# A change to a kernel

A Trainium2 kernel in Tile for eight cores. Each change is traced through the code before it is run; then its result is given, and at the end why.

## The inputs

From the reference program:

~~~python
D_MODEL = 1024
BATCH = 1
SEQ = 1024
DEPTH = 1
CHUNK = 64
POOL_WIDTH = 512
POOL_WINDOWS = (2, 4, 8, 16)
POOL_GROUPS = len(POOL_WINDOWS)
POOL_GROUP_DIM = POOL_WIDTH // POOL_GROUPS
HEAD_DIM = 64
N_Q_HEADS = 8
N_KV_HEADS = 2
GQA_GROUP = N_Q_HEADS // N_KV_HEADS
WINDOW = 128
WINDOW_CHUNKS = WINDOW // CHUNK
ROPE_THETA = 500000.0
ROT_DIM = HEAD_DIM // 4
Q_WIDTH = N_Q_HEADS * HEAD_DIM
KV_WIDTH = N_KV_HEADS * HEAD_DIM
IN_WIDTH = POOL_WIDTH + Q_WIDTH + 2 * KV_WIDTH + 2 * D_MODEL
SPLITS = (POOL_WIDTH,
          POOL_WIDTH + Q_WIDTH,
          POOL_WIDTH + Q_WIDTH + KV_WIDTH,
          POOL_WIDTH + Q_WIDTH + 2 * KV_WIDTH,
          POOL_WIDTH + Q_WIDTH + 2 * KV_WIDTH + D_MODEL)
PEER_HEADS = 8
PEER_QDIM = 256
PEER_HALF = PEER_QDIM // 2
N_KEYS = 128
N_EXPERTS = N_KEYS * N_KEYS
PEER_TOPK = 16
PEER_BLOCK = 128
EPS = 1e-6
kernel_name = "chunk_causal_pool_swa_peer_hybrid"
_drawn_inputs = setup_float32
def setup_float32(seed: int = 0) -> dict:
    key = jax.random.key(0)
    ks = jax.random.split(key, 17)
    f32 = jnp.float32
    n = lambda k, shape: jax.random.normal(k, shape, f32)
    return {
        "x": n(ks[0], (BATCH, SEQ, D_MODEL)),
        "g_mix": 1.0 + 0.02 * n(ks[1], (DEPTH, D_MODEL)),
        "w_in": n(ks[2], (DEPTH, D_MODEL, IN_WIDTH)) * D_MODEL ** -0.5,
        "w_pool_grp": n(ks[3], (DEPTH, POOL_GROUPS, POOL_GROUP_DIM, POOL_GROUP_DIM)) * POOL_GROUP_DIM ** -0.5,
        "pool_scale": 1.0 + 0.02 * n(ks[4], (DEPTH, POOL_WIDTH)),
        "attn_sinks": 0.5 * n(ks[5], (DEPTH, N_Q_HEADS)),
        "w_branch_pool": n(ks[6], (DEPTH, POOL_WIDTH, D_MODEL)) * POOL_WIDTH ** -0.5,
        "w_branch_attn": n(ks[7], (DEPTH, Q_WIDTH, D_MODEL)) * Q_WIDTH ** -0.5,
        "w_out": n(ks[8], (DEPTH, D_MODEL, D_MODEL)) * D_MODEL ** -0.5,
        "g_ffn": 1.0 + 0.02 * n(ks[9], (DEPTH, D_MODEL)),
        "w_peer_q": n(ks[10], (DEPTH, D_MODEL, PEER_HEADS * PEER_QDIM)) * D_MODEL ** -0.5,
        "peer_keys_1": n(ks[11], (DEPTH, N_KEYS, PEER_HALF)) * PEER_HALF ** -0.5,
        "peer_keys_2": n(ks[12], (DEPTH, N_KEYS, PEER_HALF)) * PEER_HALF ** -0.5,
        "expert_down": n(ks[13], (DEPTH, N_EXPERTS, D_MODEL)) * D_MODEL ** -0.5,
        "expert_up": n(ks[14], (DEPTH, N_EXPERTS, D_MODEL)) * PEER_HEADS ** -0.5,
        "g_final": 1.0 + 0.02 * n(ks[15], (D_MODEL,)),
    }
def setup_float32(seed=0):
    import zlib
    import numpy as np
    out = dict(_drawn_inputs(seed))
    spreads = {}
    factors = {'g_mix': 2.83, 'pool_scale': 9.47, 'attn_sinks': 64.0, 'g_final': 23.536, 'g_ffn': 22.391}
    for name, (base, spread) in spreads.items():
        noise = np.random.default_rng([zlib.crc32(name.encode()), seed]).standard_normal(out[name].shape)
        drawn = base * np.exp(spread * noise) if base else spread * noise
        out[name] = __import__('jax').numpy.asarray(drawn.astype(out[name].dtype))
    for name, factor in factors.items():
        out[name] = (out[name] * factor).astype(out[name].dtype)
    return out
def setup_inputs():
    return {k: jnp.asarray(v).astype(jnp.bfloat16) for k, v in setup_float32(0).items()}
~~~

## The kernel

This version passes the check below. Parts that the changes do not touch are left out, as marked.

~~~python
import numpy as np
import ml_dtypes
import concourse.bass as bass
import concourse.tile as tile
from concourse import mybir
BF = mybir.dt.bfloat16
F32 = mybir.dt.float32
I32 = mybir.dt.int32
ACTF = mybir.ActivationFunctionType
ALU = mybir.AluOpType
AX = mybir.AxisListType
CORES = ("core_a", "core_b", "hbm")
GROUPS = [list(range(8))]
CAND = [(0, 1, 16), (1, 2, 8), (2, 3, 5), (3, 4, 4), (4, 5, 3), (5, 8, 2), (8, 16, 1)]
NCAND = sum((a1 - a0) * nb for a0, a1, nb in CAND)
def input_shard_spec():
# ... lines 17 to 22 stand in the diff
    pos = np.arange(1024, dtype=np.float32)
    inv = (np.float32(500000.0) ** (-np.arange(0, 16, 2, dtype=np.float32) / np.float32(16))).astype(np.float32)
    ang = pos[:, None] * inv[None, :]
    c, s = np.cos(ang), np.sin(ang)
    rope = np.zeros((1088, 32), np.float32)
    rope[64:, 0:8] = c
    rope[64:, 8:16] = c
    rope[64:, 16:24] = -s
    rope[64:, 24:32] = s
    mask = np.zeros((8, 64), np.float32)
    mask[0] = -1e30
    band = np.zeros((2, 128, 4, 128), np.float32)
    bandh = np.zeros((2, 64, 4, 128), np.float32)
    for v in range(2):
        for g, w in enumerate((2, 4, 8, 16)):
# ... lines 38 to 45 left out
    sel = np.zeros((128, 2, 32), np.float32)
    for r in range(8):
        for a in range(16):
            for h in range(2):
                sel[r * 16 + a, h, h * 16 + a] = 1.0
    cslot = np.zeros((128, NCAND), np.int32)
    k = 0
    for a0, a1, nb in CAND:
        for a in range(a0, a1):
            for b in range(nb):
                cslot[:, k] = a * 16 + b
                k += 1
    return rope, mask.astype(bf), band.astype(bf), bandh.astype(bf), sel.astype(bf), cslot
class _Mem:
# ... lines 60 to 62 left out
    def tile(self, shape, dtype, name, at=None):
        n = int(np.prod(shape[1:])) * (2 if dtype == BF else 4)
        n = (n + 31) // 32 * 32
        if at is None:
            for r in self.free:
                if r[1] - r[0] >= n:
                    off = r[0]
                    r[0] += n
                    break
            else:
                raise ValueError(f"no room for {name}: {n}")
        else:
            off = int(at * 1024)
        return self.pool.tile(shape, dtype, name=name, offset=off)
def kernel(tc, ins, outs):
# ... lines 78 to 83 left out
    sel_d = nc.inline_tensor(sel_np, name="sel_tab")
    cslot_d = nc.inline_tensor(cslot_np, name="cslot_tab")
    idb_d = nc.inline_tensor(np.eye(128, dtype=np.float32).astype(ml_dtypes.bfloat16), name="idb_tab")
    idf_d = nc.inline_tensor(np.eye(128, dtype=np.float32), name="idf_tab")
    x_d = ins["x"][0]
    w_in = ins["w_in"][0].rearrange("(k p) n -> p k n", p=128)
    out = outs[0][0] if len(outs[0].shape) == 3 else outs[0]
    sy, ve, sc, pe, gp = nc.sync, nc.vector, nc.scalar, nc.tensor, nc.gpsimd
# ... lines 92 to 94 left out
    win0 = sy.snap((pid * 128 + 960) % 1024, min_val=0, max_val=960)
    var = sy.snap((pid + 7) // 8, min_val=0, max_val=1)
    from contextlib import ExitStack
    with ExitStack() as top:
        cp = top.enter_context(tc.tile_pool(name="const", bufs=1))
        def load(t, src, eng=sy):
            eng.dma_start(out=t, in_=src)
        tps = top.enter_context(tc.tile_pool(name="tps", bufs=2, space=bass.MemoryType.PSUM))
        ps = pps = top.enter_context(tc.tile_pool(name="ps", bufs=3, space=bass.MemoryType.PSUM))
        pb = top.enter_context(tc.tile_pool(name="pb", bufs=3, space=bass.MemoryType.PSUM))
        mp = top.enter_context(tc.tile_pool(name="mem", bufs=1))
        pp = _Mem(mp, [(132, 160)])
        pl = _Mem(mp, [(116, 132), (160, 188)])
        x_own = cp.tile([128, 1024], BF, name="x_own")
# ... lines 109 to 115 stand in the diff
        load(x_win[0:64], x_d[bass.ds(win0, 64), :])
        load(x_win[64:128], x_d[bass.ds(own0, 64), :])
        load(w_qkv[:, 2:4], w_in[:, 2:4, 512:1280])
        load(w_qkv[:, 4:6], w_in[:, 4:6, 512:1280])
        load(w_qkv[:, 6:8], w_in[:, 6:8, 512:1280])
        rope_o = pp.tile([128, 32], F32, name="rope_o")
        rope_w = pp.tile([64, 32], F32, name="rope_w")
        vecs = pp.tile([12, 128], BF, name="vecs")
        load(vecs[0:8], ins["g_mix"][0].rearrange("(k p) -> k p", p=128), gp)
        load(vecs[8:12], ins["pool_scale"][0].rearrange("(k p) -> k p", p=128), gp)
        sk_all = pp.tile([128, 8], BF, name="sk_all")
        load(sk_all[:], ins["attn_sinks"][0:1, :].to_broadcast((128, 8)), gp)
        load(rope_o[:], rope_d[bass.ds(own0 + 64, 128), :])
        load(rope_w[:], rope_d[bass.ds(own0, 64), :])
        maskr = pp.tile([128, 64], BF, name="maskr")
        load(maskr[:], mask_d[bass.ds(pid, 1), :].to_broadcast((128, 64)))
        w_p = pp.tile([128, 8, 512], BF, name="w_p", at=76)
        load(w_p[:], w_in[:, :, 0:512])
        w_gp = pp.tile([128, 8, 1024], BF, name="w_gp", at=32)
        load(w_gp[:], w_in[:, :, 1280:2304])
        w_grp = pl.tile([128, 4, 128], BF, name="w_grp")
        band = pl.tile([128, 4, 128], BF, name="band")
        bandh = pl.tile([64, 4, 128], BF, name="bandh")
        load(band[:], band_d[bass.ds(var, 1), :, :, :].rearrange("v s g t -> (v s) g t"))
        load(bandh[:], bandh_d[bass.ds(var, 1), :, :, :].rearrange("v s g t -> (v s) g t"))
        load(w_grp[:], ins["w_pool_grp"][0].rearrange("g c d -> c g d"))
        w_ga = pp.tile([128, 8, 1024], BF, name="w_ga", at=48)
        load(w_ga[:], w_in[:, :, 2304:3328])
        w_bp = pp.tile([128, 4, 1024], BF, name="w_bp", at=84)
        load(w_bp[:], ins["w_branch_pool"][0].rearrange("(g d) n -> d g n", g=4))
        w_ba = pp.tile([128, 4, 1024], BF, name="w_ba", at=92)
        wba = ins["w_branch_attn"][0].rearrange("(g j d) n -> g d j n", g=2, j=4)
        for g in range(2):
            load(w_ba[64 * g:64 * g + 64], wba[g])
        w_out = pp.tile([128, 8, 1024], BF, name="w_out", at=100)
        wo_src = ins["w_out"][0].rearrange("(k p) n -> p k n", p=128)
        for k2 in range(4):
# ... lines 153 to 177 stand in the diff
        gp.tensor_copy(iota_e[:], iota_k[:].unsqueeze(2).to_broadcast((128, 128, 16)))
        nhalf = cp.tile([128, 2], F32, name="nhalf")
        gp.memset(nhalf[:], -0.5)
        wu = cp.tile([128, 256], BF, name="wu")
        ve.memset(wu[:], 0.0)
        wu_ps = pb.tile([128, 256], F32, name="wu_ps", tag="pb")
        for _ in range(28):
            pe.matmul(wu_ps[:], lhsT=wu[:, 0:128], rhs=wu[:], start=True, stop=True)
        def rstd(r, ss, p0=0, ss2=None):
            ve.tensor_scalar(out=r, in0=ss, scalar1=1e-6 if ss2 is None else ss2, scalar2=None if ss2 is None else 1e-6,
                             op0=ALU.add, op1=ALU.bypass if ss2 is None else ALU.add)
            gp.tensor_tensor(out=r, in0=r, in1=nhalf[p0:p0 + r.shape[0], 0:r.shape[1]], op=ALU.pow)
        def mean_sq(junk, x, acc):
            sc.activation(junk, x, ACTF.Square, scale=1.0 / 32, accum_out=acc)
        junk = pl.tile([128, 1024], F32, name="junk")
        hT = pp.tile([128, 8, 192], BF, name="hT")
        gT = pp.tile([128, 12], F32, name="gT")
        tpv = tps.tile([128, 8, 128], BF, name="tp", tag="tp")
        pe.transpose(tpv[:, 0, 0:12], vecs[:], idb[0:12, 0:12])
        ve.tensor_copy(gT[:], tpv[:, 0, 0:12])
        psc = gT[:, 8:12]
        tp1 = tps.tile([128, 8, 128], BF, name="tp", tag="tp")
        for k in range(8):
            pe.transpose(tp1[:, k], x_own[:, 128 * k:128 * k + 128], idb[:])
        ve.tensor_tensor(out=hT[:, :, 64:192], in0=tp1[:], in1=gT[:, 0:8].unsqueeze(2).to_broadcast((128, 8, 128)),
                         op=ALU.mult)
        tp2 = tps.tile([128, 8, 128], BF, name="tp", tag="tp")
        for k in range(8):
            pe.transpose(tp2[:, k, 0:64], x_win[0:64, 128 * k:128 * k + 128], idb[0:64, 0:64])
        ve.tensor_tensor(out=hT[:, :, 0:64], in0=tp2[:, :, 0:64],
                         in1=gT[:, 0:8].unsqueeze(2).to_broadcast((128, 8, 64)), op=ALU.mult)
        ssx = pp.tile([128, 2], F32, name="ssx")
        r2 = pp.tile([128, 2], F32, name="r2")
        mean_sq(junk[:], x_own[:], ssx[:, 0:1])
        mean_sq(junk[:], x_win[:], ssx[:, 1:2])
        rstd(r2[:], ssx[:])
        rh = pp.tile([128, 1], F32, name="rh")
        ve.tensor_scalar(out=rh[:], in0=r2[:, 0:1], scalar1=0.5, scalar2=None, op0=ALU.mult)
        r_o, r_w = r2[:, 0:1], r2[:, 1:2]
        def mm8(ps, lo, hi, w, c0, c1):
            for k in range(8):
                pe.matmul(ps, lhsT=hT[:, k, lo:hi], rhs=w[:, k, c0:c1], start=(k == 0), stop=(k == 7))
        q_ps = pps.tile([128, 512], F32, name="q_ps", tag="ps")
        mm8(q_ps[:], 64, 192, w_qkv, 0, 512)
        kv_ps = pps.tile([128, 512], F32, name="kv_ps", tag="ps")
        mm8(kv_ps[:, 0:256], 64, 192, w_qkv, 512, 768)
        kvw_ps = pps.tile([128, 512], F32, name="kvw_ps", tag="ps")
# ... lines 225 to 230 left out
        def rope(ps, nh, n, tab, r, tag):
            a = pl.tile([n, nh, 16], F32, name="ra_" + tag)
            b = pl.tile([n, nh, 16], F32, name="rb_" + tag)
            bc = lambda lo, hi: tab[:, lo:hi].unsqueeze(1).to_broadcast((n, nh, hi - lo))
            for o, i, lo, hi in ((a[:], ps[:, :, 0:16], 0, 16), (b[:, :, 0:8], ps[:, :, 8:16], 16, 24),
                                 (b[:, :, 8:16], ps[:, :, 0:8], 24, 32)):
                ve.scalar_tensor_tensor(out=o, in0=i, scalar=r, in1=bc(lo, hi), op0=ALU.mult, op1=ALU.mult)
            return a, b
        qv = q_ps[:].rearrange("p (h d) -> p h d", d=64)
        kv = kv_ps[:, 0:128].rearrange("p (h d) -> p h d", d=64)
        kvw = kvw_ps[0:64, 0:128].rearrange("p (h d) -> p h d", d=64)
        for g in range(2):
            sc.mul(q_sb[:, :, g, 16:64], qv[:, 4 * g:4 * g + 4, 16:64], r_o)
# ... lines 244 to 248 left out
        ve.tensor_tensor(out=k_sb[:, :, 0:16], in0=a[:], in1=b[:], op=ALU.add)
        sc.mul(kw_sb[:, :, 16:64], kvw[:, :, 16:64], r_w[0:64])
        a, b = rope(kvw, 2, 64, rope_w[:], r_w[0:64], "kw")
        ve.tensor_tensor(out=kw_sb[:, :, 0:16], in0=a[:], in1=b[:], op=ALU.add)
# ... lines 253 to 256 left out
        tp3 = tps.tile([128, 8, 128], BF, name="tp", tag="tp")
# ... lines 258 to 274 left out
        for g in range(2):
            h4 = slice(4 * g, 4 * g + 4)
            s_ps = pb.tile([128, 2, 2, 128], F32, name="s_ps", tag="pb")
# ... lines 278 to 287 left out
            for bk in range(4 * g, 4 * g + 4):
                sc.activation(exps[:, bk], s_ps[:, bk // 2 % 2, bk % 2], ACTF.Exp, bias=negm[:, bk:bk + 1],
                              scale=0.125, accum_out=rs[:, bk:bk + 1])
# ... lines 291 to 305 left out
        ve.scalar_tensor_tensor(out=p_lo[:], in0=p_ps[:], scalar=r_o, in1=p_hi[:], op0=ALU.mult, op1=ALU.subtract)
        sc.mul(pw_hi[:], pw_ps[0:64], r_w[0:64])
        ve.scalar_tensor_tensor(out=pw_lo[:], in0=pw_ps[0:64], scalar=r_w[0:64], in1=pw_hi[:], op0=ALU.mult,
                                op1=ALU.subtract)
        pl_ps = pb.tile([128, 4, 128], F32, name="pl_ps", tag="pb")
        for g in range(4):
            cs = slice(128 * g, 128 * g + 128)
            pe.matmul(pl_ps[:, g], lhsT=p_hi[:, cs], rhs=band[:, g], start=True, stop=False)
            pe.matmul(pl_ps[:, g], lhsT=p_lo[:, cs], rhs=band[:, g], start=False, stop=False)
            pe.matmul(pl_ps[:, g], lhsT=pw_hi[:, cs], rhs=bandh[:, g], start=False, stop=False)
            pe.matmul(pl_ps[:, g], lhsT=pw_lo[:, cs], rhs=bandh[:, g], start=False, stop=True)
        pl_hi = pp.tile([128, 4, 128], BF, name="pl_hi")
        pl_lo = pp.tile([128, 4, 128], BF, name="pl_lo")
        sc.copy(pl_hi[:], pl_ps[:])
        ve.tensor_tensor(out=pl_lo[:], in0=pl_ps[:], in1=pl_hi[:], op=ALU.subtract)
        yg_ps = pb.tile([128, 4, 128], F32, name="yg_ps", tag="pb")
# ... lines 322 to 327 left out
        ve.tensor_tensor(out=yg[:], in0=yg_ps[:], in1=psc.unsqueeze(2).to_broadcast((128, 4, 128)), op=ALU.mult)
        sc.copy(yg_hi[:], yg[:])
        ve.tensor_tensor(out=yg_lo[:], in0=yg[:], in1=yg_hi[:], op=ALU.subtract)
        tp4 = tps.tile([128, 8, 128], BF, name="tp", tag="tp")
        for bk in range(8):
            pe.transpose(tp4[:, bk], exps[:, bk], idb[:])
        ve.tensor_copy(PT[:], tp4[:])
        a_ps = pb.tile([128, 4, 128], F32, name="a_ps", tag="pb")
# ... lines 336 to 345 left out
        for nm, w in (("gp", w_gp), ("ga", w_ga)):
            for hf in range(2):
                g_ps = pps.tile([128, 512], F32, name="g_ps", tag="ps")
                mm8(g_ps[:], 64, 192, w, 512 * hf, 512 * hf + 512)
                th[nm, hf] = pl.tile([128, 512], F32, name=f"th_{nm}{hf}")
                sc.activation(th[nm, hf][:], g_ps[:], ACTF.Tanh, scale=rh[:])
        m_sb = pl.tile([128, 1024], BF, name="m_sb")
        mT = pl.tile([128, 8, 128], BF, name="mT")
        for hf in range(2):
            cs = slice(512 * hf, 512 * hf + 512)
            yp_ps = pb.tile([128, 512], F32, name="yp_ps", tag="pb")
            for g in range(4):
                pe.matmul(yp_ps[:], lhsT=yg_hi[:, g], rhs=w_bp[:, g, cs], start=(g == 0), stop=False)
                pe.matmul(yp_ps[:], lhsT=yg_lo[:, g], rhs=w_bp[:, g, cs], start=False, stop=(g == 3))
            ya_ps = pb.tile([128, 512], F32, name="ya_ps", tag="pb")
            for g in range(4):
                pe.matmul(ya_ps[:], lhsT=aT[:, g], rhs=w_ba[:, g, cs], start=(g == 0), stop=(g == 3))
            t0, t1 = th["gp", hf], th["ga", hf]
            ve.scalar_tensor_tensor(out=t1[:], in0=t1[:], scalar=1.0, in1=ya_ps[:], op0=ALU.add, op1=ALU.mult)
            ve.scalar_tensor_tensor(out=t0[:], in0=t0[:], scalar=1.0, in1=yp_ps[:], op0=ALU.add, op1=ALU.mult)
            ve.tensor_tensor(out=m_sb[:, cs], in0=t0[:], in1=t1[:], op=ALU.add)
            tp5 = tps.tile([128, 8, 128], BF, name="tp", tag="tp")
            for k in range(4 * hf, 4 * hf + 4):
                pe.transpose(tp5[:, k], m_sb[:, 128 * k:128 * k + 128], idb[:])
            sc.copy(mT[:, 4 * hf:4 * hf + 4], tp5[:, 4 * hf:4 * hf + 4])
        x1 = cp.tile([128, 1024], F32, name="x1")
        ssf = pl.tile([128, 2], F32, name="ssf")
        r_f = cp.tile([128, 1], F32, name="r_f")
        o_pss = [pps.tile([128, 512], F32, name="o_ps", tag="ps") for _ in range(2)]
        for kh in range(2):
            for hf in range(2):
                for k in range(4 * kh, 4 * kh + 4):
                    pe.matmul(o_pss[hf][:], lhsT=mT[:, k], rhs=w_out[:, k, 512 * hf:512 * hf + 512],
# ... lines 379 to 406 stand in the diff
        Gr = [GrP[j // 2][:, j % 2] for j in range(8)]
# ... lines 408 to 462 stand in the diff
            for k in range(8):
                pe.matmul(a_ps[:], lhsT=dTs[e][:, k], rhs=hA[:, 4 * hf:4 * hf + 4, k], start=(k == 0), stop=(k == 7))
            sc.activation(acts[e // 4][:, e % 4, 4 * hf:4 * hf + 4], a_ps[:], ACTF.Gelu_apprx_tanh)
        AB = {}
        def onehot(j):
            tt = slice(16 * j, 16 * j + 16)
            A = ep.tile([128, 128, 16], BF, name=f"A{j}", at=(160, 24)[j % 2])
            B = ep.tile([128, 128, 16], BF, name=f"B{j}", at=(164, 28)[j % 2])
            bc = lambda i: slots[:, i, tt].unsqueeze(1).to_broadcast((128, 128, 16))
            ve.tensor_tensor(out=B[:], in0=iota_e[:], in1=bc(1), op=ALU.is_equal)
            ve.tensor_tensor(out=A[:], in0=iota_e[:], in1=bc(0), op=ALU.is_equal)
            ve.tensor_tensor(out=A[:], in0=A[:], in1=bc(2), op=ALU.mult)
            AB[j] = A, B, ep.tile([128, 128, 16], BF, name=f"Gs{j}", at=168 + 4 * (j % 2))
        def gmat(j, q):
            A, B, Gs = AB[j]
            g_ps = pb.tile([128, 4, 128], F32, name="gg_ps", tag="pb")
            for t in range(4):
                pe.matmul(g_ps[:, t], lhsT=B[:, :, 4 * q + t], rhs=A[:, :, 4 * q + t], start=True, stop=True)
            (sc.copy if q % 2 else ve.tensor_copy)(Gs[:, :, 4 * q:4 * q + 4].rearrange("p i t -> p t i"), g_ps[:])
# ... lines 482 to 501 stand in the diff
            na = a1 - a0
            o = cand[:, :, k0:k0 + na * nb].rearrange("p h (a b) -> p h a b", b=nb)
            i0 = vv[:, 0, :, a0:a1].unsqueeze(3).to_broadcast((128, 8, na, nb))
            i1 = vv[:, 1, :, 0:nb].unsqueeze(2).to_broadcast((128, 8, na, nb))
            ve.tensor_tensor(out=o, in0=i0, in1=i1, op=ALU.add)
            k0 += na * nb
        ve.scalar_tensor_tensor(
            out=cand[:].bitcast(I32), in0=cand[:].bitcast(I32), scalar=-256,
            in1=cslot[:].unsqueeze(1).to_broadcast((128, 8, NCAND)), op0=ALU.bitwise_and, op1=ALU.bitwise_or)
        t16 = ep.tile([128, 8, 16], F32, name="t16")
        for h in range(8):
# ... lines 513 to 528 stand in the diff
        ve.tensor_scalar(out=ab_i[:, 1], in0=tf, scalar1=15, scalar2=None, op0=ALU.bitwise_and)
        ve.tensor_copy(ab[:], ab_i[:])
        iota_a = ep.tile([128, 16, 128], BF, name="iota_a", at=176)
        gp.tensor_copy(iota_a[:], iota_k[:, 0:16].unsqueeze(2).to_broadcast((128, 16, 128)))
        eq = ep.tile([128, 2, 16, 128], BF, name="eq", at=160)
        for f in range(2):
            ve.tensor_tensor(out=eq[:, f], in0=ab[:, f].unsqueeze(1).to_broadcast((128, 16, 128)),
                             in1=iota_a[:], op=ALU.is_equal)
# ... lines 537 to 571 stand in the diff
            W = Wt[j] = ep.tile([128, 16, 8, 16], BF, name=f"W{j}", at=32 + 4 * (j % 2))
            for q in range(4):
                es_ = slice(4 * q, 4 * q + 4)
                ve.tensor_tensor(out=W[:, es_], in0=acts[q][:, :, :, 16 * j:16 * j + 16],
                                 in1=Gr[j][:, :, es_].rearrange("p r i t -> p i r t"), op=ALU.mult)
        def up_mm(j, hf, es=range(16)):
            if hf == 0:
                Yt[j] = ep.tile([128, 1024], BF, name=f"Y{j}", at=40 + 2 * (j % 2))
            cs = slice(512 * hf, 512 * hf + 512)
            if es[0] == 0:
                yps[0] = ps.tile([128, 512], F32, name="y_ps", tag="ps")
            for e in es:
                pe.matmul(yps[0][:], lhsT=Wt[j][:, e].rearrange("p r t -> p (r t)"), rhs=up[e // 4][:, e % 4, cs],
                          start=(e == 0), stop=(e == 15))
            if es[-1] != 15:
                return
            if j == 7 and hf == 1:
                sc.copy(Yt[j][:, 512:768], yps[0][:, 0:256])
# ... lines 590 to 595 stand in the diff
            elif hf == 1:
# ... lines 597 to 632 stand in the diff
            if j < 7:
# ... lines 634 to 649 stand in the diff
~~~

## The check

Each version is built for the chip and then run in the instruction-level simulator with its race detector on. The run must end, and the outputs must be finite and agree with the reference within bounds. A version can fail by a data race, a semaphore race, a deadlock, NaN or inf, wrong values, a read of memory that it has not written, or a refusal by the build. The simulator fills memory that was never written with NaN and refuses most reads of bytes that still belong to an earlier tile. Tile gives a tile its slot at its first write; tiles of one tag take their slots in the order in which the code first writes them, while other ready work may be reordered; a deadlock over slots is found when the kernel is built.

## Change 1, to the kernel above

~~~diff
--- before.py
+++ after.py
@@ -17,6 +17,7 @@
     return {
         "expert_down": (None, CORES, None),
         "expert_up": (None, CORES, None),
+        "w_peer_q": (None, None, CORES),
     }
 def _tables():
     bf = ml_dtypes.bfloat16
@@ -109,7 +110,6 @@
         x_win = pp.tile([128, 1024], BF, name="x_win")
         w_qkv = pp.tile([128, 8, 768], BF, name="w_qkv", at=64)
         idb = cp.tile([128, 128], BF, name="idb")
-        idf = cp.tile([128, 128], F32, name="idf")
         load(idb[:], idb_d[:, :], sc)
         load(w_qkv[:, 0:2], w_in[:, 0:2, 512:1280], sc)
         load(x_own[:], x_d[bass.ds(own0, 128), :])
@@ -153,25 +153,22 @@
             load(w_out[:, 2 * k2:2 * k2 + 2], wo_src[:, 2 * k2:2 * k2 + 2])
         g_ffn = pl.tile([128, 1024], BF, name="g_ffn")
         load(g_ffn[:], ins["g_ffn"][0:1, :].to_broadcast((128, 1024)))
-        load(idf[:], idf_d[:, :])
         kb = cp.tile([128, 2, 128], BF, name="kb")
-        cslot = cp.tile([128, NCAND], I32, name="cslot")
         load(kb[:, 0], ins["peer_keys_1"][0])
         load(kb[:, 1], ins["peer_keys_2"][0])
+        wq = pp.tile([128, 8, 256], BF, name="wq", at=0)
+        load(wq[:], ins["w_peer_q"][0].rearrange("(k p) n -> p k n", p=128))
+        dn = ins["expert_down"][0].rearrange("(e p) d -> p e d", p=128)
+        D = [pp.tile([128, 4, 1024], BF, name=f"D{q}", at=32 + 8 * q) for q in range(4)]
+        for q in range(2):
+            load(D[q][:], dn[:, 4 * q:4 * q + 4])
+        cslot = cp.tile([128, NCAND], I32, name="cslot")
         load(cslot[:], cslot_d[:, :])
-        wq = pp.tile([128, 8, 2048], BF, name="wq", at=0)
-        wq_src = ins["w_peer_q"][0].rearrange("(k p) n -> p k n", p=128)
-        for q4 in range(4):
-            load(wq[:, :, 512 * q4:512 * q4 + 512], wq_src[:, :, 512 * q4:512 * q4 + 512])
         sinkt = pp.tile([128, 2, 2, 2], BF, name="sinkt")
         for j2 in range(2):
             rw = slice(64 * j2, 64 * j2 + 64)
             for c in range(2):
                 gp.tensor_copy(sinkt[rw, :, c], sk_all[rw].rearrange("p (g jp j2) -> p j2 g jp", g=2, jp=2)[:, j2])
-        g_fin = cp.tile([128, 1024], BF, name="g_fin")
-        sel = cp.tile([128, 2, 32], BF, name="sel")
-        load(g_fin[:], ins["g_final"][:].unsqueeze(0).to_broadcast((128, 1024)))
-        load(sel[:], sel_d[:, :, :])
         iota_k = cp.tile([128, 128], I32, name="iota_k")
         gp.iota(iota_k[:], pattern=[[1, 128]], base=0, channel_multiplier=0)
         iota_e = cp.tile([128, 128, 16], BF, name="iota_e")
@@ -379,28 +376,23 @@
                               start=(k == 0), stop=(k == 7))
         hf32 = pl.tile([128, 1024], F32, name="hf32")
         hb = pl.tile([128, 1024], BF, name="hb")
-        g_hi = cp.tile([128, 8, 128], BF, name="g_hi")
-        g_lo = cp.tile([128, 8, 128], BF, name="g_lo")
-        h_hi = pl.tile([128, 8, 128], BF, name="h_hi")
+        h_T = cp.tile([128, 8, 128], BF, name="h_T")
         for hf in range(2):
             cs = slice(512 * hf, 512 * hf + 512)
             ve.scalar_tensor_tensor(out=x1[:, cs], in0=o_pss[hf][:], scalar=0.5, in1=x_own[:, cs], op0=ALU.mult, op1=ALU.add)
+            mean_sq(junk[:, cs], x1[:, cs], ssf[:, hf:hf + 1])
+        for hf in range(2):
+            cs = slice(512 * hf, 512 * hf + 512)
             ve.tensor_tensor(out=hf32[:, cs], in0=x1[:, cs], in1=g_ffn[:, cs], op=ALU.mult)
-            f_ps = pb.tile([128, 4, 128], F32, name="f_ps", tag="pb")
+        rstd(r_f[:], ssf[:, 0:1], 0, ssf[:, 1:2])
+        ve.tensor_scalar(out=hb[:, 0:512], in0=hf32[:, 0:512], scalar1=r_f[:], scalar2=None, op0=ALU.mult)
+        sc.mul(hb[:, 512:1024], hf32[:, 512:1024], r_f[:])
+        for hf in range(2):
+            tp6 = tps.tile([128, 8, 128], BF, name="tp", tag="tp")
             for k in range(4):
                 kk = 4 * hf + k
-                pe.transpose(f_ps[:, k], hf32[:, 128 * kk:128 * kk + 128], idf[:])
-            sc.copy(g_hi[:, 4 * hf:4 * hf + 4], f_ps[:])
-            ve.tensor_tensor(out=g_lo[:, 4 * hf:4 * hf + 4], in0=f_ps[:], in1=g_hi[:, 4 * hf:4 * hf + 4], op=ALU.subtract)
-        for hf in range(2):
-            cs = slice(512 * hf, 512 * hf + 512)
-            mean_sq(junk[:, cs], x1[:, cs], ssf[:, hf:hf + 1])
-        rstd(r_f[:], ssf[:, 0:1], 0, ssf[:, 1:2])
-        ve.tensor_scalar(out=hb[:], in0=hf32[:], scalar1=r_f[:], scalar2=None, op0=ALU.mult)
-        tp6 = tps.tile([128, 8, 128], BF, name="tp", tag="tp")
-        for k in range(8):
-            pe.transpose(tp6[:, k], hb[:, 128 * k:128 * k + 128], idb[:])
-        sc.copy(h_hi[:], tp6[:])
+                pe.transpose(tp6[:, k], hb[:, 128 * kk:128 * kk + 128], idb[:])
+            (ve.tensor_copy, sc.copy)[hf](h_T[:, 4 * hf:4 * hf + 4], tp6[:, 0:4])
         ep = _Mem(mp, [(184, 189)])
         hA = ep.tile([128, 8, 8, 128], BF, name="hA", at=64)
         GrP = [ep.tile([128, 2, 8, 16, 16], BF, name=f"GrP{g}", at=(80, 88, 132, 140)[g]) for g in range(4)]
@@ -408,55 +400,34 @@
         Yr = [ep.tile([128, 1024], BF, name=f"Yr{j}", at=96 + 2 * j if j < 2 else 144 + 2 * j) for j in range(8)]
         Or = hA[:].rearrange("p r k t -> p r (k t)")
         up_src = ins["expert_up"][0].rearrange("(e p) d -> p e d", p=128)
-        dn = ins["expert_down"][0].rearrange("(e p) d -> p e d", p=128)
-        D = [ep.tile([128, 4, 1024], BF, name=f"D{q}", at=32 + 8 * q) for q in range(4)]
         cc = top.enter_context(tc.collective(
-            replica_groups=GROUPS, sems=22,
+            replica_groups=GROUPS, sems=25,
             shared_outs=[hA[:]] + [t[:] for t in GrP] + [t[:] for t in Yr]))
-        sh, sg, sY, sO = cc.sems[0], cc.sems[1:9], cc.sems[9:18], cc.sems[18:22]
-        inc = cc.remote_dma_broadcast_einops(hA[:], h_hi[:], remote_sem=sh, repeat="R p k t -> S p R k t")
-        for q in range(4):
-            gp.tensor_copy(D[q][0:1, 0, 0:8], h_hi[0:1, 0, 0:8])
+        sh, sx, sg, sY, sO = cc.sems[0:2], cc.sems[2], cc.sems[3:11], cc.sems[11:20], cc.sems[20:25]
+        for hf in range(2):
+            kh = slice(4 * hf, 4 * hf + 4)
+            cc.remote_dma_broadcast_einops(hA[:, :, kh], h_T[:, kh], remote_sem=sh[hf], repeat="R p k t -> S p R k t")
+        for q in (2, 3):
+            gp.tensor_copy(D[q][0:1, 0, 0:8], h_T[0:1, 0, 0:8])
             load(D[q][:], dn[:, 4 * q:4 * q + 4])
-        cc.wait_inc(sh, 16, acquire=[hA[:]])
+        g_fin = cp.tile([128, 1024], BF, name="g_fin")
+        sel = cp.tile([128, 2, 32], BF, name="sel")
+        load(g_fin[:], ins["g_final"][:].unsqueeze(0).to_broadcast((128, 1024)))
+        load(sel[:], sel_d[:, :, :])
         kT2 = ep.tile([128, 2, 128], BF, name="kT2")
         tpk = tps.tile([128, 8, 128], BF, name="tp", tag="tp")
         for i in range(2):
             pe.transpose(tpk[:, i], kb[:, i], idb[:])
         ve.tensor_copy(kT2[:], tpk[:, 0:2])
         PEO = mybir.EngineType.PE
-        sp = ep.tile([128, 16, 128], F32, name="sp", at=124)
-        qh = ep.tile([128, 16, 128], BF, name="qh", at=116)
-        ql = ep.tile([128, 16, 128], BF, name="ql", at=120)
-        def scores(q4):
-            s_ps = pb.tile([128, 4, 128], F32, name="ps_ps", tag="pb")
-            for i in range(4):
-                c = 4 * q4 + i
-                pe.matmul(s_ps[:, i], lhsT=qh[:, c], rhs=kT2[:, c % 2], start=True, stop=False)
-                pe.matmul(s_ps[:, i], lhsT=ql[:, c], rhs=kT2[:, c % 2], start=False, stop=True)
-            for i in range(4):
-                ve.scalar_tensor_tensor(
-                    out=sp[:, 4 * q4 + i].bitcast(I32), in0=s_ps[:, i].bitcast(I32), scalar=-128,
-                    in1=iota_k[:], op0=ALU.bitwise_and, op1=ALU.bitwise_or)
-        top.enter_context(tc.manual_schedule(engines={PEO}))
-        for q4 in range(4):
-            q_ps = ps.tile([128, 4, 128], F32, name="pq_ps", tag="ps")
-            for i in range(4):
-                c0 = 512 * q4 + 128 * i
-                for k in range(8):
-                    pe.matmul(q_ps[:, i], lhsT=wq[:, k, c0:c0 + 128], rhs=g_hi[:, k], start=(k == 0), stop=False)
-                    pe.matmul(q_ps[:, i], lhsT=wq[:, k, c0:c0 + 128], rhs=g_lo[:, k], start=False, stop=(k == 7))
-                if i == 1 and q4 > 0:
-                    scores(q4 - 1)
-            sc.copy(qh[:, 4 * q4:4 * q4 + 4], q_ps[:])
-            ve.tensor_tensor(out=ql[:, 4 * q4:4 * q4 + 4], in0=q_ps[:], in1=qh[:, 4 * q4:4 * q4 + 4], op=ALU.subtract)
         acts = [ep.tile([128, 4, 8, 128], BF, name=f"act{q}", at=100 + 8 * q) for q in range(4)]
         dTs = {}
+        top.enter_context(tc.manual_schedule(engines={PEO}))
         def down_t(e):
             tpd = tps.tile([128, 8, 128], BF, name="tp", tag="tp")
             for k in range(8):
                 pe.transpose(tpd[:, k], D[e // 4][:, e % 4, 128 * k:128 * k + 128], idb[:])
-            dTs[e] = ep.tile([128, 8, 128], BF, name=f"dT{e}", at=180 + 2 * (e % 2))
+            dTs[e] = ep.tile([128, 8, 128], BF, name=f"dT{e}", at=16 + 2 * (e % 6) if e % 6 < 4 else 172 + 2 * (e % 6))
             sc.copy(dTs[e][:], tpd[:])
         def down_mm(e, hf):
             a_ps = ps.tile([128, 4, 128], F32, name="ac_ps", tag="ps")
@@ -482,20 +453,49 @@
             if q == 3:
                 cc.remote_dma_broadcast_einops(Gr[j], Gs[:], remote_sem=sg[j], rearrange="R p (S i) t -> S p R i t",
                                                sizes={"i": 16})
-        down_t(0)
-        scores(3)
+        for e in range(5):
+            down_t(e)
+        sp = ep.tile([128, 16, 128], F32, name="sp", at=124)
+        qh = ep.tile([128, 2, 1024], BF, name="qh", at=116)
+        ql = ep.tile([128, 2, 1024], BF, name="ql", at=120)
+        q_pss = [(ps, pb)[i % 2].tile([128, 512], F32, name="pq_ps", tag=("ps", "pb")[i % 2]) for i in range(4)]
+        for kh in range(2):
+            cc.wait_inc(sh[kh], 16, acquire=[hA[:, :, 4 * kh:4 * kh + 4]])
+            for th_ in range(2):
+                for f in range(2):
+                    for k in range(4 * kh, 4 * kh + 4):
+                        pe.matmul(q_pss[2 * th_ + f][:], lhsT=wq[:, k, 128 * f:128 * f + 128], rhs=hA[:, 4 * th_:4 * th_ + 4, k],
+                                  start=(k == 0), stop=(k == 7))
+        for th_ in range(2):
+            for f in range(2):
+                cs = slice(512 * th_, 512 * th_ + 512)
+                sc.copy(qh[:, f, cs], q_pss[2 * th_ + f][:])
+                ve.tensor_tensor(out=ql[:, f, cs], in0=q_pss[2 * th_ + f][:], in1=qh[:, f, cs], op=ALU.subtract)
+        def scores(t2):
+            s_ps = pb.tile([128, 4, 128], F32, name="ps_ps", tag="pb")
+            for i in range(4):
+                tk, f = 2 * t2 + i // 2, i % 2
+                ts_ = slice(128 * tk, 128 * tk + 128)
+                pe.matmul(s_ps[:, i], lhsT=qh[:, f, ts_], rhs=kT2[:, f], start=True, stop=False)
+                pe.matmul(s_ps[:, i], lhsT=ql[:, f, ts_], rhs=kT2[:, f], start=False, stop=True)
+            for i in range(4):
+                ve.scalar_tensor_tensor(
+                    out=sp[:, 4 * t2 + i].bitcast(I32), in0=s_ps[:, i].bitcast(I32), scalar=-128,
+                    in1=iota_k[:], op0=ALU.bitwise_and, op1=ALU.bitwise_or)
+        scores(0)
+        scores(1)
         v16 = ep.tile([128, 16, 16], F32, name="v16")
         for c in range(16):
             ve.max(out=v16[:, c, 0:8], in_=sp[:, c])
             ve.match_replace(out=sp[:, c], in_to_replace=v16[:, c, 0:8], in_values=sp[:, c], imm_value=-3e38)
             ve.max(out=v16[:, c, 8:16], in_=sp[:, c])
-        ii = ep.tile([128, 16, 16], I32, name="ii", at=0)
+        ii = ep.tile([128, 16, 16], I32, name="ii", at=4)
         ve.tensor_scalar(out=ii[:], in0=v16[:].bitcast(I32), scalar1=127, scalar2=None, op0=ALU.bitwise_and)
         i16x = ep.tile([128, 2, 16, 8, 16], BF, name="i16x", at=116)
         iv = ii[:].rearrange("p (h f) a -> p f a h", f=2)
         for f in range(2):
-            sc.copy(i16x[:, f], iv[:, f].unsqueeze(3).to_broadcast((128, 16, 8, 16)))
-        cand = ep.tile([128, 8, NCAND], F32, name="cand", at=1)
+            gp.tensor_copy(i16x[:, f], iv[:, f].unsqueeze(3).to_broadcast((128, 16, 8, 16)))
+        cand = ep.tile([128, 8, NCAND], F32, name="cand", at=5)
         vv = v16[:].rearrange("p (h f) a -> p f h a", f=2)
         k0 = 0
         for a0, a1, nb in CAND:
@@ -513,16 +513,16 @@
             ve.max(out=t16[:, h, 0:8], in_=cand[:, h])
             ve.match_replace(out=cand[:, h], in_to_replace=t16[:, h, 0:8], in_values=cand[:, h], imm_value=-3e38)
             ve.max(out=t16[:, h, 8:16], in_=cand[:, h])
-        gt = ep.tile([128, 8, 16], F32, name="gt", at=4)
+        gt = ep.tile([128, 8, 16], F32, name="gt", at=7.5)
         gs = ep.tile([128, 8], F32, name="gs")
         gb = ep.tile([128, 128], BF, name="gb")
         ve.tensor_tensor(out=gt[:], in0=t16[:], in1=t16[:, :, 0:1].to_broadcast((128, 8, 16)), op=ALU.subtract)
-        sc.activation(gt[:], gt[:], ACTF.Exp, scale=r_f[:])
+        sc.activation(gt[:], gt[:], ACTF.Exp)
         ve.tensor_reduce(out=gs[:], in_=gt[:], op=ALU.add, axis=AX.X)
         ve.reciprocal(gs[:], gs[:])
         ve.tensor_tensor(out=gb[:].rearrange("p (h k) -> p h k", k=16), in0=gt[:],
                          in1=gs[:].unsqueeze(2).to_broadcast((128, 8, 16)), op=ALU.mult)
-        ab_i = ep.tile([128, 2, 128], I32, name="ab_i", at=3)
+        ab_i = ep.tile([128, 2, 128], I32, name="ab_i", at=6.625)
         ab = ep.tile([128, 2, 128], BF, name="ab")
         tf = t16[:].rearrange("p h k -> p (h k)").bitcast(I32)
         ve.tensor_scalar(out=ab_i[:, 0], in0=tf, scalar1=4, scalar2=15, op0=ALU.logical_shift_right, op1=ALU.bitwise_and)
@@ -537,35 +537,48 @@
         ve.tensor_tensor(out=eq[:], in0=eq[:], in1=i16x[:].rearrange("p f a h k -> p f a (h k)"), op=ALU.mult)
         for n in (8, 4, 2, 1):
             ve.tensor_tensor(out=eq[:, :, 0:n], in0=eq[:, :, 0:n], in1=eq[:, :, n:2 * n], op=ALU.add)
-        up = [ep.tile([128, 4, 1024], BF, name=f"up{q}", at=8 * q) for q in range(3)]
-        for q4 in (1, 2, 0):
-            load(up[q4][:], up_src[:, 4 * q4:4 * q4 + 4])
-        E0 = 4
+        up = [ep.tile([128, 4, 1024], BF, name=f"up{q}", at=8 * q) for q in range(2)]
+        def load_up(q):
+            load(up[q][:], up_src[:, 4 * q:4 * q + 4])
+        load_up(1)
+        E0 = 5
         for e in range(16):
             down_mm(e, 0)
+            if e == 0:
+                scores(2)
             if e == E0:
                 tps1 = tps.tile([128, 8, 128], BF, name="tp", tag="tp")
                 pe.transpose(tps1[:, 0], eq[:, 0, 0], idb[:])
                 pe.transpose(tps1[:, 1], eq[:, 1, 0], idb[:])
                 pe.transpose(tps1[:, 2], gb[:], idb[:])
-                slots = ep.tile([128, 3, 128], BF, name="slots")
-                ve.tensor_copy(slots[:], tps1[:, 0:3])
+                mine = ep.tile([128, 3, 128], BF, name="mine")
+                ve.tensor_copy(mine[:], tps1[:, 0:3])
+                slots = Yr[7][:, 0:384].rearrange("p (i t) -> p i t", i=3)
+                cc.remote_dma_broadcast_einops(Yr[7][:, 0:384], mine[:].rearrange("p i t -> p (i t)"), remote_sem=sx,
+                                               rearrange="R (S a) n -> S (R a) n", sizes={"a": 16})
+                cc.wait_inc(sx, 16, acquire=[Yr[7][:, 0:384]])
+                load_up(0)
                 onehot(0)
                 onehot(1)
-            j = e - E0 - 1
+            j = e - E0 - 2
             if 0 <= j < 8:
                 gmat(j, 0)
                 gmat(j, 1)
-            if e < 15:
-                down_t(e + 1)
+            if e < 11:
+                down_t(e + 5)
             down_mm(e, 1)
+            if e == 0:
+                scores(3)
             if 0 <= j < 8:
                 gmat(j, 2)
                 gmat(j, 3)
                 if j < 6:
                     onehot(j + 2)
+            if e == 11:
+                up.append(ep.tile([128, 4, 1024], BF, name="up2", at=48))
+                load_up(2)
         up.append(ep.tile([128, 4, 1024], BF, name="up3", at=24))
-        load(up[3][:], up_src[:, 12:16])
+        load_up(3)
         Wt, Yt = {}, {}
         def weight(j):
             cc.wait_inc(sg[j], 16, acquire=[Gr[j]])
@@ -590,6 +603,11 @@
                 ve.tensor_copy(Yt[j][:, 768:1024], yps[0][:, 256:512])
             else:
                 sc.copy(Yt[j][:, cs], yps[0][:])
+            if j == 7 and hf == 0:
+                xh, xl = ep.tile([128, 1024], BF, name="xh", at=160), ep.tile([128, 1024], BF, name="xl", at=162)
+                sc.copy(xh[:], x1[:])
+                gp.tensor_tensor(out=xl[:], in0=x1[:], in1=xh[:], op=ALU.subtract)
+                fin["x"] = xh, xl
             if j == 7:
                 cc.remote_dma_broadcast_einops(Yr[j][:, cs], Yt[j][:, cs], remote_sem=sY[7 + hf],
                                                rearrange="R (S a) n -> S (R a) n", sizes={"a": 16})
@@ -597,36 +615,53 @@
                 cc.remote_dma_broadcast_einops(Yr[j][:], Yt[j][:], remote_sem=sY[j], rearrange="R (S a) n -> S (R a) n",
                                                sizes={"a": 16})
         yps, fin = [None], {}
-        def finish(g, hf):
+        def finish(g, js):
             rows = slice(32 * g, 32 * g + 32)
-            cs = slice(512 * hf, 512 * hf + 512)
-            if hf == 0:
-                cc.wait_inc(sY[2 * g], 16, acquire=[Yr[2 * g][:]])
-                xo = ep.tile([128, 1024], F32, name=f"xo{g}", at=44)
-                ob = ep.tile([128, 1024], BF, name=f"ob{g}", at=176 + 2 * (g % 2))
-                fin[g] = xo, ob, cp.tile([128, 3], F32, name="ss", tag="ss")
-            xo, ob, ss = fin[g]
-            if hf == 0 or g == 3:
-                jj = 2 * g + 1
-                cc.wait_inc(sY[jj + (hf if g == 3 else 0)], 16, acquire=[Yr[jj][:, cs] if g == 3 else Yr[jj][:]])
-            f_ps = pb.tile([128, 512], F32, name="fi_ps", tag="pb")
-            for q in range(2):
-                pe.matmul(f_ps[rows], lhsT=sel[:, q], rhs=Yr[2 * g + q][:, cs], start=(q == 0), stop=(q == 1))
-            ve.tensor_tensor(out=xo[rows, cs], in0=f_ps[rows], in1=x1[rows, cs], op=ALU.add)
-            mean_sq(ob[rows, cs], xo[rows, cs], ss[rows, hf:hf + 1])
-            ve.tensor_tensor(out=xo[rows, cs], in0=xo[rows, cs], in1=g_fin[rows, cs], op=ALU.mult)
-        def scale(g):
+            key = js[-1]
+            xo = ep.tile([128, 1024], F32, name=f"xo{key}", at=44 if key != 7 else 164)
+            ob = ep.tile([128, 1024], BF, name=f"ob{key}", at=176 + 2 * (key // 2 % 2) if key != 7 else 168)
+            ss = cp.tile([128, 3], F32, name="ss", tag="ss")
+            fin[key] = xo, ob, ss
+            f_pss = []
+            for hf in range(2):
+                cs = slice(512 * hf, 512 * hf + 512)
+                f_ps = pb.tile([128, 512], F32, name="fi_ps", tag="pb")
+                f_pss.append(f_ps)
+                if key == 7:
+                    for i in range(2):
+                        pe.matmul(f_ps[rows], lhsT=idb[:, rows], rhs=fin["x"][i][:, cs], start=(i == 0), stop=False)
+            for hf in range(2):
+                cs = slice(512 * hf, 512 * hf + 512)
+                f_ps = f_pss[hf]
+                for jj in js:
+                    if jj == 7:
+                        cc.wait_inc(sY[jj + hf], 16, acquire=[Yr[jj][:, cs]])
+                    elif hf == 0:
+                        cc.wait_inc(sY[jj], 16, acquire=[Yr[jj][:]])
+                    pe.matmul(f_ps[rows], lhsT=sel[:, jj % 2], rhs=Yr[jj][:, cs], start=(jj == js[0] and jj != 7),
+                              stop=(jj == js[-1]))
+                if key == 7:
+                    src = f_ps[rows]
+                else:
+                    ve.tensor_tensor(out=xo[rows, cs], in0=f_ps[rows], in1=x1[rows, cs], op=ALU.add)
+                    src = xo[rows, cs]
+                mean_sq(ob[rows, cs], src, ss[rows, hf:hf + 1])
+                ve.tensor_tensor(out=xo[rows, cs], in0=src, in1=g_fin[rows, cs], op=ALU.mult)
+        def scale(g, js):
             rows = slice(32 * g, 32 * g + 32)
-            xo, ob, ss = fin[g]
+            key = js[-1]
+            xo, ob, ss = fin[key]
             rstd(ss[rows, 2:3], ss[rows, 0:1], 32 * g, ss[rows, 1:2])
             ve.tensor_scalar(out=ob[rows, 0:512], in0=xo[rows, 0:512], scalar1=ss[rows, 2:3], scalar2=None, op0=ALU.mult)
             sc.mul(ob[rows, 512:1024], xo[rows, 512:1024], ss[rows, 2:3])
-            cc.remote_dma_broadcast_einops(Or[rows], ob[rows], remote_sem=sO[g], repeat="R p n -> S p R n")
-        out_v = out[:, :].rearrange("(r g a) n -> g a r n", r=8, g=4)
-        def store(g):
-            rows = slice(32 * g, 32 * g + 32)
-            cc.wait_inc(sO[g], 16, acquire=[Or[rows]])
-            load(out_v[g], Or[rows])
+            ar = slice(16 * js[0], 16 * js[-1] + 16)
+            cc.remote_dma_broadcast_einops(Or[ar], ob[ar], remote_sem=sO[(1, 3, 5, 6, 7).index(key)],
+                                           repeat="R p n -> S p R n")
+        out_v = out[:, :].rearrange("(r a) n -> a r n", r=8)
+        def store(js):
+            ar = slice(16 * js[0], 16 * js[-1] + 16)
+            cc.wait_inc(sO[(1, 3, 5, 6, 7).index(js[-1])], 16, acquire=[Or[ar]])
+            load(out_v[ar], Or[ar])
         top.enter_context(tc.manual_schedule(engines={PEO, mybir.EngineType.DVE}))
         weight(0)
         for j in range(8):
@@ -634,16 +669,15 @@
                 weight(j + 1)
             up_mm(j, 0)
             if j >= 2 and j % 2 == 0:
-                for hf in range(2):
-                    finish(j // 2 - 1, hf)
-                scale(j // 2 - 1)
-            if j < 7:
-                up_mm(j, 1)
+                finish(j // 2 - 1, (j - 2, j - 1))
+                scale(j // 2 - 1, (j - 2, j - 1))
+            if j == 7:
+                finish(3, (6,))
+                scale(3, (6,))
+            up_mm(j, 1)
             if j >= 3 and j % 2 == 1:
-                store((j - 3) // 2)
-        up_mm(7, 1, range(13))
-        finish(3, 0)
-        up_mm(7, 1, range(13, 16))
-        finish(3, 1)
-        scale(3)
-        store(3)
+                store((j - 3, j - 2))
+        store((6,))
+        finish(3, (7,))
+        scale(3, (7,))
+        store((7,))
~~~

### Trace

1. The diff, hunk by hunk.
 - Shard spec: `w_peer_q` is split over cores on its last axis, leaving 2048/8 = 256 columns each.
 - `idf` and its load go.
 - `wq` shrinks to [128, 8, 256] at 0. `D` becomes four `pp` tiles at 32 to 64 KiB, with `D[0]` and `D[1]` loaded early. `g_fin` and `sel` move later.
 - FFN norm: `g_hi`, `g_lo`, `h_hi` become one bf16 `h_T`, with `tp6` in two halves.
 - Collective: 25 semaphores, split as `sh` 2, `sx` 1, `sg` 8, `sY` 9, `sO` 5. `hA` is sent in two halves.
 - `scores` is redefined over token chunks, and its calls move. `dT` gets six places.
 - Five `down_t`, the query matmuls with `q_pss` on tags `ps` and `pb`, then `scores(0)` and `scores(1)`.
 - `ii`, `cand`, `gt`, `ab_i` move. `i16x` is copied by GpSimd. `exp` loses `r_f`.
 - Expert loop: E0 = 5, `scores(2)` and `scores(3)` inside, slots exchanged through `Yr[7]`, new `up` loading.
 - Tail: `xh`, `xl`, and `finish`, `scale`, `store` keyed by `js`.

2. Do the early `D` loads overwrite weights in use? `w_gp` is 8·1024·2 = 16 KiB at 32 to 48. `D[0]` and `D[1]` cover the same bytes, and the gate matmuls that read `w_gp` come later in the code. A tile's release depends on all its accessors, so these loads wait for the `mm8` reads of `w_gp`. Those reads need `hT` and the `w_gp` load, both issued earlier on the page, and nothing from `D`. No cycle is visible. `D[2]` and `D[3]` (48 to 64, over `w_ga`) are first written by `gp.tensor_copy(D[q][0:1, 0, 0:8], h_T[0:1, 0, 0:8])`, after `h_T`.

3. Semaphores: 2 + 1 + 8 + 9 + 5 = 25 matches `sems=25`. `sO` indexes (1, 3, 5, 6, 7) give five. `sY[7 + hf]` reaches 8. Each wait is for 16 on a semaphore with one use.

4. Query matmuls. `hA[:, 4 * th_:4 * th_ + 4, k]` is 4·128 = 512 columns, `wq[:, k, 128f:...]` is 128 columns, and the output is one bank. `q_pss` takes two `ps` and two `pb` banks, and the four groups interleave in different banks, so one group's `start` clears no other group's bits. The Trainium skill states that a start clears only the 2 KiB bank it writes, in the quadrants it touches. The third `pb` bank serves `scores(0)`, and `scores(1)` takes one freed by the `sc.copy`/subtract pair.

5. Who writes `sp`? It is a new tile [128, 16, 128] fp32, 8192 bytes at 124 to 132 KiB. Its main writer is `out=sp[:, 4 * t2 + i]` in `scores(t2)`. By hand: `scores(0)` writes rows 0 to 3; `scores(1)` writes 4 to 7; `scores(2)` writes 8 to 11; `scores(3)` writes 12 to 15.

6. Who reads `sp`, and when? After `scores(0)` and `scores(1)` the code goes straight to `for c in range(16): ve.max(out=v16[:, c, 0:8], in_=sp[:, c])`. Trip c = 0 reads row 0, written. Trip c = 7 reads row 7, written. Trip c = 8 reads row 8, bytes 128 KiB onward, which no earlier instruction writes. Trip c = 15 reads row 15, also unwritten.

7. Could the later calls still come first? `scores(2)` and `scores(3)` stand under `if e == 0:` inside `for e in range(16)`, which is traced after the `v16` loop, `ii`, `cand`, `t16`, `gt` and `eq`. Dependencies come from access history in the order traced: row 8's `max` has no producer to wait for, and the later score write is ordered after that read. Reordering of ready work cannot turn the pair into write-then-read. The removed code had called `scores(3)` before this loop, with the other three calls in the `q4` loop, so all sixteen rows were written.

8. Could another write fill those rows? The only other writer of `sp` is `match_replace`, and at c = 8 it follows the first `max`. The tile is declared fresh, and 116 to 132 KiB earlier belonged to `pl` tiles, so rows 8 to 15 hold either another tile's bytes or unwritten fill. The access is refused. This is certain on every schedule.

9. Remaining places. `v16` feeds `cand` for chunks 4 to 7, so half the tokens are affected. Slot exchange: `mine` rows (S a) go to partitions (R a), that is head and rank, which is the layout `onehot` needs. `Yr[7]` is reused by the last `Y`; a peer sends that only after `weight(7)` waited on `sg[7]`, which needs this core's `Gs7` and so its last `slots` read. That reuse is ordered.

10. Space. `ep`'s 5120 bytes hold `kT2` 512, `v16` 1024, `t16` 512, `gs` 32, `gb` 256, `ab` 512, `mine` 768: 3616. `up2` at 48 covers `D[2]`, last read by `down_t(11)` at e = 6 and first overwritten at e = 11. `dT` at 16 to 24 and 180 to 184 meets neither `up[0]`, `up[1]` nor `A`/`B` at 24 to 32. `acts[2]` at 116 is first written at e = 8, after `i16x` is consumed.

11. Tail. For key 7, `xh` and `xl` are added by `idb[:, rows]` with `start=(i == 0)`, and the `Yr[7]` matmul has `start` False, so it accumulates in the same bank. `gp.tensor_tensor` for `xl` reads only SBUF. Replacing `g_hi`/`g_lo` by one bf16 `h_T` adds query rounding; its effect against the bounds cannot be settled from the page.

12. Weighing: steps 6 to 8 give a read of eight unwritten rows of `sp`, met on every schedule before any output. The precision question of step 11 comes later and is only possible. The forecast is a refused or invalid read of `sp[:, 8]`.

Verdict before the run: it reads memory that it has not written, or goes out of bounds (chance of passing: 3 in 100).

### Result

The version read memory that it had not written, or went out of bounds.

~~~text
concourse.bass_interp.WorkerFailure: Worker process crashed during simulation: 1 (exit code 1), 2 (exit code 1), 3 (exit code 1), 4 (exit code 1), 5 (exit code 1), 6 (exit code 1), 7 (exit code 1), 8 (exit code 1)
Worker 1 raised RuntimeError: Attempt to read data for sbuf tensor sp_672 (id: 110) accessed memory that's uninitialized
(The other workers' errors are in this exception's `raised`, and on stderr.)
~~~

## Trying a fix

Steps 5 to 8 found this fault. The message's sbuf tensor `sp_672` is their `sp`, refused as uninitialized; it prints no row, and by those steps the first unwritten one is row 8. All sixteen rows must be written before the `v16` loop.

~~~diff
--- before.py
+++ after.py
@@ -485,4 +485,6 @@
         scores(0)
         scores(1)
+        scores(2)
+        scores(3)
         v16 = ep.tile([128, 16, 16], F32, name="v16")
         for c in range(16):
@@ -545,6 +547,4 @@
         for e in range(16):
             down_mm(e, 0)
-            if e == 0:
-                scores(2)
             if e == E0:
                 tps1 = tps.tile([128, 8, 128], BF, name="tp", tag="tp")
@@ -568,6 +568,4 @@
                 down_t(e + 5)
             down_mm(e, 1)
-            if e == 0:
-                scores(3)
             if 0 <= j < 8:
                 gmat(j, 2)
~~~

Four calls write four rows each, 16 in all, before the first `max`. They also read `qh` and `ql` before `i16x` takes the same 116 to 124 KiB. The two added `pb` tiles wait only for the `q_pss` copies and for the reads of `scores(0)`, none of which needs a later matmul, so no slot cycle appears. What remains is a hidden fault in the slot exchange or tail, or the rounding of queries from one bf16 `h_T`. Chance of passing: 80 in 100.

The patched version passed the check.

The run confirms that sixteen written rows before the `v16` loop are enough; the patched version was not run on a chip. The patch cures the fault. It gives up the interleaving of `scores(2)` and `scores(3)` with `down_mm(0, 0)` and `down_mm(0, 1)`. Moving the `v16` loop and all its consumers behind `scores(3)` in the expert loop would be another place to mend.

## Why change 1 failed

The rule that decides the case is program order: a read traced before any write of its row has no producer to wait for. It comes from the code. Before the change, `scores(3)` and the three calls in the `q4` loop all stood ahead of the `v16` loop. A chip would be harmed: by the code's order, chunks 4 to 7 would be selected from leftover SBUF bytes, giving wrong experts for half the tokens (not run).

The trace in hindsight. The forecast was right, by the right cause. Steps 5 to 7 decided it and hold.

The space sum in step 10 recounts to 3616 bytes of 5120. That step leaves unmentioned that `i16x` at 116 to 124 KiB lies on `qh` and `ql`, which `scores(2)` and `scores(3)` read later in the failing version; in the patched version all four calls come before `i16x`.

Step 8's claim that 116 to 132 KiB earlier belonged to `pl` is borne out by `pl = _Mem(mp, [(116, 132), (160, 188)])`; which `pl` tile held the bytes of rows 8 to 15 depends on left-out lines. Step 11's precision doubt is settled for the check: the patched version keeps the single `h_T` and passed.

To carry over. When a producer function's calls are moved into a later loop, list which rows each call writes and compare them with every row the consumer loop reads before that point; either the consumer moves too, or the calls stay ahead of it.
